# A change to a kernel

A Trainium2 kernel in Tile for eight cores. Each change is traced through the code before it is run; then its result is given, and at the end why.

## The inputs

From the reference program:

~~~python
D_MODEL = 1024
BATCH = 1
SEQ = 1024
DEPTH = 1
HEAD_DIM = 128
N_Q_HEADS = D_MODEL // HEAD_DIM
N_KV_HEADS = 2
D_ATTN = N_Q_HEADS * HEAD_DIM
D_KV = N_KV_HEADS * HEAD_DIM
WINDOW = 128
BLOCK = 128
ROPE_THETA = 10000.0
D_RNN = (5 * D_MODEL) // 4
RNN_BLOCK_W = 128
N_RNN_BLOCKS = D_RNN // RNN_BLOCK_W
CONV_W = 4
CONV_LEFT = 2
LRU_C = 8.0
N_DIRS = 2
ALPHA = (2.0 * DEPTH) ** 0.25
BETA = (8.0 * DEPTH) ** -0.25
LN_EPS = 1e-5
kernel_name = "hybrid_swa_rglru_deepnorm_encoder"
_drawn_inputs = setup_float32
def setup_float32(seed: int = 0) -> dict:
    key = jax.random.key(0)
    ks = jax.random.split(key, 20)
    total = 2 * D_ATTN + 2 * D_KV + 2 * D_RNN + 2 * D_MODEL
    f32 = jnp.float32
    x = jax.random.normal(ks[0], (BATCH, SEQ, D_MODEL), f32)
    col_scale = jnp.concatenate([
        jnp.ones((D_ATTN + D_KV,), f32),
        jnp.full((D_KV,), BETA, f32),
        jnp.ones((D_ATTN + 2 * D_RNN + 2 * D_MODEL,), f32)])
    w_in = jax.random.normal(ks[1], (DEPTH, D_MODEL, total), f32) * (D_MODEL ** -0.5) * col_scale
    b_in = 0.01 * jax.random.normal(ks[2], (DEPTH, total), f32)
    attn_sink = 0.5 * jax.random.normal(ks[3], (DEPTH, N_Q_HEADS), f32)
    conv_w = 0.5 * jax.random.normal(ks[4], (DEPTH, CONV_W, D_RNN), f32)
    conv_b = 0.01 * jax.random.normal(ks[5], (DEPTH, D_RNN), f32)
    gshape = (DEPTH, N_DIRS, N_RNN_BLOCKS, RNN_BLOCK_W, RNN_BLOCK_W)
    lru_wa = jax.random.normal(ks[6], gshape, f32) * (RNN_BLOCK_W ** -0.5)
    lru_ba = 0.01 * jax.random.normal(ks[7], (DEPTH, N_DIRS, D_RNN), f32)
    lru_wx = jax.random.normal(ks[8], gshape, f32) * (RNN_BLOCK_W ** -0.5)
    lru_bx = 0.01 * jax.random.normal(ks[9], (DEPTH, N_DIRS, D_RNN), f32)
    a_c = jax.random.uniform(ks[10], (DEPTH, N_DIRS, D_RNN), f32, 0.9, 0.999)
    a0 = a_c ** (1.0 / LRU_C)
    lru_lambda = jnp.log(a0) - jnp.log1p(-a0)
    w_branch_attn = jax.random.normal(ks[11], (DEPTH, D_ATTN, D_MODEL), f32) * (D_ATTN ** -0.5) * BETA
    w_branch_rnn = jax.random.normal(ks[12], (DEPTH, D_RNN, D_MODEL), f32) * (D_RNN ** -0.5) * BETA
    w_out = jax.random.normal(ks[13], (DEPTH, D_MODEL, D_MODEL), f32) * (D_MODEL ** -0.5) * BETA
    b_out = 0.01 * jax.random.normal(ks[14], (DEPTH, D_MODEL), f32)
    ln_gain = 1.0 + 0.02 * jax.random.normal(ks[15], (DEPTH, D_MODEL), f32)
    ln_bias = 0.02 * jax.random.normal(ks[16], (DEPTH, D_MODEL), f32)
    return {"x": x, "w_in": w_in, "b_in": b_in, "attn_sink": attn_sink,
            "conv_w": conv_w, "conv_b": conv_b, "lru_wa": lru_wa, "lru_ba": lru_ba,
            "lru_wx": lru_wx, "lru_bx": lru_bx, "lru_lambda": lru_lambda,
            "w_branch_attn": w_branch_attn, "w_branch_rnn": w_branch_rnn,
            "w_out": w_out, "b_out": b_out, "ln_gain": ln_gain, "ln_bias": ln_bias}
def setup_float32(seed=0):
    import zlib
    import numpy as np
    out = dict(_drawn_inputs(seed))
    spreads = {}
    factors = {'b_in': 6.366,
     'attn_sink': 22.57,
     'conv_b': 5.991,
     'lru_ba': 200.0,
     'lru_bx': 64.0,
     'w_branch_attn': 8.0,
     'b_out': 6.85,
     'ln_gain': 23.453,
     'ln_bias': 23.418}
    for name, (base, spread) in spreads.items():
        noise = np.random.default_rng([zlib.crc32(name.encode()), seed]).standard_normal(out[name].shape)
        drawn = base * np.exp(spread * noise) if base else spread * noise
        out[name] = __import__('jax').numpy.asarray(drawn.astype(out[name].dtype))
    for name, factor in factors.items():
        out[name] = (out[name] * factor).astype(out[name].dtype)
    return out
def setup_inputs():
    return {k: jnp.asarray(v).astype(jnp.bfloat16) for k, v in setup_float32(0).items()}
~~~

## The kernel

This version passes the check below. Parts that the changes do not touch are left out, as marked.

~~~python
import numpy as np
import ml_dtypes
import concourse.bass as bass
import concourse.tile as tile
from concourse import mybir
from concourse.libnrt import PhysicalAddress
from concourse.replica_groups import get_dma_mask_from_physical, logical_to_physical_core_id
AF = mybir.ActivationFunctionType
ALU = mybir.AluOpType
BF = mybir.dt.bfloat16
F32 = mybir.dt.float32
ENG = mybir.EngineType
# ... lines 13 to 30 left out
def _tables():
# ... lines 32 to 67 left out
        small[g, :, 8:48] = mA.reshape(-1)
        small[g, :, 48:88] = cA.reshape(-1)
        small[g, :, 88:128] = mE.reshape(-1)
    ident = np.eye(128, dtype=np.float32)
    swap = np.roll(ident, 64, axis=1)
    sel = np.zeros((2, 128, NSEL), np.float32)
    for h in range(2):
        rows = [h * 4 + i for i in range(4)] + [8 + h] + [12 + h * 4 + i for i in range(4)]
        rows += [20 + h * 5 + i for i in range(5)] + [30 + h * 5 + i for i in range(5)] + list(range(56, 111))
        for c, r in enumerate(rows):
            sel[h, r, c] = 1.0
        brow = [10 + h] + [40 + h * 4 + i for i in range(4)] + [48 + h * 4 + i for i in range(4)]
        for c, r in enumerate(brow):
            if c == 0:
                sel[h, r, 80:208] = 1.0
            else:
                sel[h, r, 207 + c] = 1.0
    return rope, mask, small, np.stack([ident, swap]), sel
def kernel(tc: tile.TileContext, ins: dict, outs: list) -> None:
    nc = tc.nc
    bf = ml_dtypes.bfloat16
    rope_np, mask_np, small_np, mats_np, sel_np = _tables()
    rope_d = nc.inline_tensor(rope_np.astype(bf), name="ropetab")
    mask_d = nc.inline_tensor(mask_np.astype(bf), name="masktab")
    small_d = nc.inline_tensor(small_np, name="smalltab")
    mats_d = nc.inline_tensor(mats_np.astype(bf), name="matstab")
    sel_d = nc.inline_tensor(sel_np.astype(bf), name="seltab")
    out = outs[0]
    x = ins["x"]
    w_in = ins["w_in"]
    pid = nc.sync.partition_id()
    h = pid % 2
    g = pid // 2
    hp_ = nc.tensor.partition_id() % 2
    first = (hp_ * (-128)) + 128
    PS = bass.MemoryType.PSUM
    with tc.tile_pool(name="sb", bufs=1) as sb, tc.tile_pool(name="ps", bufs=6, space=PS) as ps, tc.tile_pool(name="tp", bufs=2, space=PS) as tpp, tc.tile_pool(name="wt", bufs=6) as wt_:
        ea_cm = tc.tile_pool(name="ea", bufs=1)
        ea = ea_cm.__enter__()
        mats = sb.tile([128, 2, 128], BF, name="mats")
        nc.scalar.dma_start(out=mats[:], in_=mats_d[:, :, :].rearrange("m p f -> p m f"))
        ident = mats[:, 0, :]
        swap = mats[:, 1, :]
        idf = sb.tile([128, 128], F32, name="idf")
        nc.vector.tensor_copy(idf[:], ident)
        prow = sb.tile([111, 128], BF, name="prow")
        nc.scalar.dma_start(out=prow[0:56, :], in_=ins["b_in"][0].rearrange("(r p) -> r p", p=128))
        nc.scalar.dma_start(out=prow[56:61, :], in_=ins["conv_b"][0].rearrange("(n p) -> n p", p=128))
        nc.scalar.dma_start(out=prow[61:81, :], in_=ins["conv_w"][0].rearrange("j (n p) -> (j n) p", p=128))
# ... lines 117 to 123 stand in the diff
        nc.sync.dma_start(out=xin[:, 0, :], in_=xs[bass.ds(lo, 128), :])
        hi = nc.s_assert_within(256 * g + 256 - (g > 2) * 128, 256, 896)
        nc.sync.dma_start(out=xin[:, 3, :], in_=xs[bass.ds(hi, 128), :])
        w3 = w_in[0].rearrange("(k p) c -> p k c", p=128)
        def wload(name, col0, width, off, pieces=1):
            t = wt_.tile([128, 8, width], BF, name=name, tag="w")
            st_ = 8 // pieces
            for i in range(pieces):
                nc.sync.dma_start(out=t[:, i * st_:(i + 1) * st_, :], in_=w3[:, i * st_:(i + 1) * st_, bass.ds(off + col0, width)])
            return t
        sel = sb.tile([128, NSEL], BF, name="sel")
        nc.sync.dma_start(out=sel[:], in_=sel_d[bass.ds(h, 1)].rearrange("o p f -> p (o f)"))
        wxr = wload("wxr", 2560, 640, h * 640, 2)
        small = sb.tile([128, 128], F32, name="small")
        nc.sync.dma_start(out=small[:], in_=small_d[bass.ds(g, 1), :, :].rearrange("o p f -> p (o f)"))
        wlru = ea.tile([128, 2, 2, 5, 128], BF, name="wlru")
        nc.sync.dma_start(out=wlru[:, 0], in_=ins["lru_wa"][0].rearrange("d n i j -> i d n j"))
        nc.sync.dma_start(out=wlru[:, 1], in_=ins["lru_wx"][0].rearrange("d n i j -> i d n j"))
        wkk = sb.tile([128, 8, 128], BF, name="wkk")
        nc.sync.dma_start(out=wkk[:], in_=w3[:, :, bass.ds(h * 128 + 1024, 128)])
        wv = sb.tile([128, 8, 128], BF, name="wv")
        nc.sync.dma_start(out=wv[:], in_=w3[:, :, bass.ds(h * 128 + 1280, 128)])
        wq = wload("wq", 0, 512, h * 512)
        rope = ea.tile([128, 2, 512], BF, name="rope")
        nc.sync.dma_start(out=rope[:], in_=rope_d[bass.ds(g, 1)].rearrange("o p a f -> p (o a) f"))
        wgr = wload("wgr", 3840, 640, h * 640)
        mask = sb.tile([128, 2, 384], BF, name="mask")
        nc.sync.dma_start(out=mask[:], in_=mask_d[bass.ds(g, 1)].rearrange("o p a f -> p (o a) f"))
        sink = sb.tile([128, 4], F32, name="sink")
        sinkb = sb.tile([128, 4], BF, name="sinkb")
        nc.scalar.dma_start(out=sinkb[:], in_=ins["attn_sink"][:, :].to_broadcast([128, 4]))
        wga = wload("wga", 1536, 512, h * 512)
        wma = wload("wma", 5120, 512, h * 512)
        wmr = wload("wmr", 6144, 512, h * 512)
        wba = wt_.tile([128, 4, 1024], BF, name="wba", tag="w")
        nc.sync.dma_start(out=wba[:], in_=ins["w_branch_attn"][0].rearrange("(k p) c -> p k c", p=128))
        wbr = wt_.tile([128, 5, 1024], BF, name="wbr", tag="w")
        nc.sync.dma_start(out=wbr[:], in_=ins["w_branch_rnn"][0].rearrange("(k p) c -> p k c", p=128))
        xres = sb.tile([128, 1024], BF, name="xres")
        nc.sync.dma_start(out=xres[:], in_=xs[bass.ds(pid * 128, 128), :])
        wo = []
        for c in range(2):
            t = wt_.tile([128, 8, 512], BF, name="wo%d" % c, tag="w")
            nc.sync.dma_start(out=t[:], in_=ins["w_out"][0].rearrange("(k p) c -> p k c", p=128)[:, :, c * 512:(c + 1) * 512])
            wo.append(t)
        gb = sb.tile([128, 3, 1024], BF, name="gb")
        nc.sync.dma_start(out=gb[:, 2, :], in_=ins["b_out"][:, :].to_broadcast([128, 1024]))
        nc.sync.dma_start(out=gb[:, 0, :], in_=ins["ln_gain"][:, :].to_broadcast([128, 1024]))
        nc.sync.dma_start(out=gb[:, 1, :], in_=ins["ln_bias"][:, :].to_broadcast([128, 1024]))
# ... lines 173 to 179 stand in the diff
        nc.gpsimd.memset(c16[:, 1:2], EPS)
        ones = sb.tile([111, 128], BF, name="ones")
        nc.gpsimd.memset(ones[:], 1.0)
        brow = sb.tile([111, 2, 512], BF, name="brow")
        for i in range(2):
# ... lines 185 to 192 stand in the diff
                pa = PhysicalAddress.from_phys(phys, node_id=arm.node_id_4)
                m = get_dma_mask_from_physical(arm.pa.phys, phys)
                cc.remote_dma(dst, src, remote_sem=sem, pid=pa.pnc, routing_id=pa.rid, dma_engine_mask=m)
                return bin(m).count("1")
            ms = tc.manual_schedule(engines={ENG.PE, ENG.Activation, ENG.DVE, ENG.Pool})
            ms.__enter__()
            xT = sb.tile([128, 8, 512], BF, name="xT")
            for b in (1, 2, 0, 3):
                pt = (tpp if b in (1, 2) else ps).tile([128, 8, 128], BF, name="pt", tag="pt" if b in (1, 2) else "acc")
                for k in range(8):
                    nc.tensor.transpose(pt[:, k, :], xin[:, b, k * 128:(k + 1) * 128], ident)
                if b in (1, 0):
                    nc.vector.tensor_copy(xT[:, :, b * 128:(b + 1) * 128], pt[:])
                else:
                    nc.scalar.copy(xT[:, :, b * 128:(b + 1) * 128], pt[:])
            pp = tpp.tile([128, 80], F32, name="pp", tag="pt")
            nc.tensor.matmul(pp[:], lhsT=prow[:, :], rhs=sel[0:111, 0:80], start=True, stop=True)
            par = sb.tile([128, 80], F32, name="par")
            nc.vector.tensor_copy(par[:], pp[:])
            lam = par[:, 64:74]
            n4 = sb.tile([128, 10], F32, name="n4")
            lt = sb.tile([128, 10], F32, name="lt")
            lr = sb.tile([128, 10], F32, name="lr")
# ... lines 216 to 222 stand in the diff
                    nc.vector.tensor_scalar(diag[:, c, :], ident, par[:, 24 + c:25 + c], None, op0=ALU.mult)
            phalf = sb.tile([128, 80], F32, name="phalf")
            bqs = sb.tile([128, 4], F32, name="bqs")
            nc.gpsimd.tensor_scalar(phalf[:], par[:], 0.5, None, op0=ALU.mult)
            nc.gpsimd.tensor_scalar(bqs[:], par[:, 0:4], SCALE, None, op0=ALU.mult)
            nc.gpsimd.tensor_scalar(lr[:], lam, -1.0, 0.0, op0=ALU.mult, op1=ALU.max)
            nc.gpsimd.tensor_add(lr[:], lr[:], lt[:])
            nc.gpsimd.tensor_scalar(n4[:], lr[:], -4.0, None, op0=ALU.mult)
            acc = [psum() for _ in range(5)]
            for k in range(4):
                for n in range(5):
                    nc.tensor.matmul(acc[n][:, 0:259], lhsT=wxr[:, k, n * 128:(n + 1) * 128], rhs=xT[:, k, 126:385], start=(k == 0), stop=False)
            xr = ea.tile([128, 5, 260], BF, name="xr")
            for n in range(5):
                for k in range(4, 8):
                    nc.tensor.matmul(acc[n][:, 0:259], lhsT=wxr[:, k, n * 128:(n + 1) * 128], rhs=xT[:, k, 126:385], start=False, stop=(k == 7))
                nc.vector.tensor_scalar(xr[:, n, 0:259], acc[n][:, 0:259], par[:, 9 + n:10 + n], None, op0=ALU.add)
                nc.vector.tensor_scalar(xr[:, n, 0:2], xr[:, n, 0:2], small[:, 0:1], None, op0=ALU.mult)
                nc.vector.tensor_scalar(xr[:, n, 258:259], xr[:, n, 258:259], small[:, 1:2], None, op0=ALU.mult)
            xc = ea.tile([128, 5, 256], BF, name="xc")
            for n in range(5):
                pc = psum()
# ... lines 245 to 267 stand in the diff
            qb_ = ea.tile([128, 4, 256], BF, name="qb")
            v = sb.tile([128, 4, 128], BF, name="v")
            hold = {}
            def k_proj():
# ... lines 272 to 281 stand in the diff
                nc.vector.tensor_mul(t2[:], pk2[:], rope[:, 1, :])
                nc.vector.tensor_add(kT[:], t1[:], t2[:])
            def v_proj():
                pv = psum()
                for b in range(4):
# ... lines 287 to 305 stand in the diff
                sinb = rope[:, 1:2, 128:384].to_broadcast([128, 2, 256])
                nc.vector.tensor_mul(t1[:].rearrange("p (a f) -> p a f", a=2), qb_[:, hp * 2:hp * 2 + 2, :], cosb)
                nc.vector.tensor_mul(t2[:].rearrange("p (a f) -> p a f", a=2), pq2[:].rearrange("p (a f) -> p a f", a=2), sinb)
# ... lines 309 to 366 stand in the diff
                pg = psum()
                for k in range(8):
                    nc.tensor.matmul(pg[:, 0:256], lhsT=wt[:, k, n * 128:(n + 1) * 128], rhs=xT[:, k, 128:384], start=(k == 0), stop=(k == 7))
                tg = (sgr if key[0] == "r" else sga)[:, n, :]
                zg = sb.tile([128, 256], BF, name="zg", tag="zg", bufs=9)
                nc.scalar.activation(tg, pg[:, 0:256], AF.Tanh, scale=0.5, bias=phalf[:, bcol:bcol + 1])
                nc.scalar.activation(zg[:], pg[:, 0:256], AF.Identity, bias=par[:, bcol:bcol + 1])
                hold[key] = (tg, zg)
            def silu_fin(key, dst, n):
                tg, zg = hold[key]
                nc.vector.scalar_tensor_tensor(dst[:, n, :], tg, 1.0, zg[:], op0=ALU.add, op1=ALU.mult)
            smine = sb.tile([128, 2, 2, 512], BF, name="smine")
            def sig(b, i):
                wt = (wma, wmr)[i]
                pm = psum()
# ... lines 382 to 388 stand in the diff
            atn = {}
            def scores(b):
                mx = lp.tile([128, 4], F32, name="mx", tag="mx", bufs=2)
                nm = lp.tile([128, 4], F32, name="nm", tag="nm", bufs=2)
                rs = lp.tile([128, 4], F32, name="rs", tag="rs", bufs=2)
                es = lp.tile([128, 4], F32, name="es", tag="es", bufs=2)
                p = lp.tile([128, 4, 384], BF, name="p", tag="p", bufs=2)
                for hd in range(4):
                    s_ = psum()
                    nc.tensor.matmul(s_[:, 0:384], lhsT=qT[:, hd, b * 128:(b + 1) * 128], rhs=kT[:, b * 128:b * 128 + 384], start=True, stop=True)
                    sm = lp.tile([128, 384], F32, name="sm", tag="sm", bufs=2)
# ... lines 400 to 416 stand in the diff
                    pt = tpp.tile([128, 4, 128], BF, name="ptp", tag="pt")
                    for hd in range(4):
                        nc.tensor.transpose(pt[:, hd, :], p[:, hd, kb * 128:(kb + 1) * 128], ident)
                    pT = lp.tile([128, 512], BF, name="pT", tag="pT", bufs=3)
                    nc.scalar.copy(pT[:], pt[:].rearrange("p a f -> p (a f)"))
                    pTs.append(pT)
                hold["po%d" % b] = (po, pTs)
            def attend2(b):
                po, pTs = hold["po%d" % b]
# ... lines 426 to 436 stand in the diff
                    for t in range(4):
                        to = 2 * t + r % 2
                        if to != r:
# ... lines 440 to 445 stand in the diff
                nc.vector.tensor_mul(af[:], prc[:, :, 0:10].rearrange("p s k -> p k s"), small[:, 8:48].rearrange("p (k s) -> p k s", s=4))
                nc.vector.tensor_add(af[:], af[:], small[:, 48:88].rearrange("p (k s) -> p k s", s=4))
                nc.vector.tensor_mul(ef[:], prc[:, :, 10:20].rearrange("p s k -> p k s"), small[:, 88:128].rearrange("p (k s) -> p k s", s=4))
                caf = ca[:].rearrange("p k s -> p (k s)")
                aff = af[:].rearrange("p k s -> p (k s)")
# ... lines 451 to 501 stand in the diff
            mAs = {}
            def branch_a(lb, c):
                off = first if lb == 0 else (first * (-1) + 128)
                pA = psum()
                for k in range(4):
                    nc.tensor.matmul(pA[:], lhsT=ag[:, k, bass.ds(off, 128)], rhs=wba[:, k, c * 512:(c + 1) * 512], start=(k == 0), stop=(k == 3))
                mA = lp.tile([128, 512], BF, name="mA", tag="mA", bufs=4)
                nc.vector.tensor_mul(mA[:], pA[:], smg[:, c, lb, 0, :])
                mAs[lb, c] = mA
            def branch_r(lb, c):
                off = first if lb == 0 else (first * (-1) + 128)
                pR = psum()
                for k in range(5):
                    nc.tensor.matmul(pR[:], lhsT=rT[:, k, bass.ds(off, 128)], rhs=wbr[:, k, c * 512:(c + 1) * 512], start=(k == 0), stop=(k == 4))
                mR = lp.tile([128, 512], BF, name="mR", tag="mR", bufs=2)
                nc.vector.tensor_mul(mR[:], pR[:], smg[:, c, lb, 1, :])
                nc.vector.tensor_add(mp[:, lb, c * 512:(c + 1) * 512], mAs[lb, c][:], mR[:])
            for lb in range(2):
                for c in range(2):
                    branch_a(lb, c)
            for c in range(2):
                branch_r(0, c)
            for arm in tc.SwitchCoreId([ENG.Pool], n=128):
                r = arm.logical % 8
                tot = send(arm, r ^ 1, mrx[:], mp[:, 0, :], s_x)
                cc.wait_inc(s_x, tot, acquire=[mrx[:]])
            for c in range(2):
                branch_r(1, c)
            mg = lp.tile([128, 1024], BF, name="mg")
            mT = lp.tile([128, 8, 128], BF, name="mT")
            pt = tpp.tile([128, 8, 128], BF, name="pt", tag="pt")
            for c in range(2):
                nc.vector.tensor_add(mg[:, c * 512:(c + 1) * 512], mrx[:, c * 512:(c + 1) * 512], mp[:, 1, c * 512:(c + 1) * 512])
                for k in range(4 * c, 4 * c + 4):
                    nc.tensor.transpose(pt[:, k, :], mg[:, k * 128:(k + 1) * 128], ident)
            nc.scalar.copy(mT[:, 0:4, :], pt[:, 0:4, :])
            nc.scalar.copy(mT[:, 4:8, :], pt[:, 4:8, :])
            z = lp.tile([128, 1024], F32, name="z")
            bn = lp.tile([128, 2, 6], F32, name="bn")
            for c in range(2):
                pz = psum()
                for k in range(8):
                    nc.tensor.matmul(pz[:], lhsT=mT[:, k, :], rhs=wo[c][:, k, :], start=(k == 0), stop=(k == 7))
                nc.vector.tensor_add(z[:, c * 512:(c + 1) * 512], xb[:, c * 512:(c + 1) * 512], pz[:])
                nc.vector.bn_stats(bn[:, c, :], z[:, c * 512:(c + 1) * 512])
            mv = lp.tile([128, 2], F32, name="mv")
            nc.vector.bn_aggr(mv[:], bn[:])
# ... lines 549 to 571 stand in the diff
~~~

## The check

Each version is built for the chip and then run in the instruction-level simulator with its race detector on. The run must end, and the outputs must be finite and agree with the reference within bounds. A version can fail by a data race, a semaphore race, a deadlock, NaN or inf, wrong values, a read of memory that it has not written, or a refusal by the build. The simulator fills memory that was never written with NaN and refuses most reads of bytes that still belong to an earlier tile. Tile gives a tile its slot at its first write; tiles of one tag take their slots in the order in which the code first writes them, while other ready work may be reordered; a deadlock over slots is found when the kernel is built.

## Change 1, to the kernel above

~~~diff
--- before.py
+++ after.py
@@ -117,7 +117,7 @@
         nc.scalar.dma_start(out=prow[81:91, :], in_=ins["lru_ba"][0].rearrange("d (n p) -> (d n) p", p=128))
         nc.scalar.dma_start(out=prow[91:101, :], in_=ins["lru_bx"][0].rearrange("d (n p) -> (d n) p", p=128))
         nc.scalar.dma_start(out=prow[101:111, :], in_=ins["lru_lambda"][0].rearrange("d (n p) -> (d n) p", p=128))
-        xin = ea.tile([128, 4, 1024], BF, name="xin")
+        xin = wt_.tile([128, 4, 1024], BF, name="xin", tag="w")
         xs = x[0]
         nc.sync.dma_start(out=xin[:, 1:3, :], in_=xs[bass.ds(256 * g, 256), :].rearrange("(b p) d -> p b d", p=128))
         lo = nc.s_assert_within((g > 0) * (256 * g - 128), 0, 640)
@@ -173,7 +173,7 @@
         rc = sb.tile([20, 4, 128], F32, name="rc")
         smg = sb.tile([128, 2, 2, 2, 512], BF, name="smg")
         mrx = sb.tile([128, 1024], BF, name="mrx")
-        ybuf = sb.tile([128, 8, 1024], BF, name="ybuf")
+        ybuf = sb.tile([128, 2, 8, 512], BF, name="ybuf")
         nc.gpsimd.memset(rc[:], 0.0)
         c16 = sb.tile([128, 2], F32, name="c16")
         nc.gpsimd.memset(c16[:, 0:1], 1.0 / 16.0)
@@ -185,8 +185,8 @@
             nc.gpsimd.tensor_mul(brow[:, i, :].rearrange("p (c f) -> p c f", c=4), prow[:, :].rearrange("p (o f) -> p o f", o=1).to_broadcast([111, 4, 128]), sel[0:111, 208 + i * 4:212 + i * 4].rearrange("p (c o) -> p c o", o=1).to_broadcast([111, 4, 128]))
         def psum():
             return ps.tile([128, 512], F32, name="acc", tag="acc")
-        with tc.collective(replica_groups=[list(range(8))], shared_outs=[rc[:], smg[:], mrx[:], ybuf[:]], sems=5) as cc:
-            s_c, s_m, s_x, s_y, s_z = cc.sems
+        with tc.collective(replica_groups=[list(range(8))], shared_outs=[rc[:], smg[:], mrx[:], ybuf[:]], sems=7) as cc:
+            s_c, s_m, s_x, *s_y = cc.sems
             def send(arm, to, dst, src, sem):
                 base = arm.logical - arm.logical % 8
                 phys = logical_to_physical_core_id(base + to, arm.node_id_4)
@@ -216,7 +216,7 @@
             nc.scalar.activation(lt[:], lam, AF.Abs)
             nc.scalar.activation(lt[:], lt[:], AF.Exp, scale=-1.0)
             nc.scalar.activation(lt[:], lt[:], AF.Ln, bias=1.0)
-            diag = ea.tile([128, 20, 128], BF, name="diag")
+            diag = ea.tile([128, 20, 128], BF, name="diag", tag="dq")
             for n in range(5):
                 for jj in range(4):
                     c = jj * 5 + n
@@ -245,23 +245,37 @@
                 for jj in range(4):
                     nc.tensor.matmul(pc[:, 0:256], lhsT=diag[:, jj * 5 + n, :], rhs=xr[:, n, jj:jj + 256], start=(jj == 0), stop=(jj == 3))
                 nc.scalar.activation(xc[:, n, :], pc[:, 0:256], AF.Identity, bias=par[:, 19 + n:20 + n])
-            st = sb.tile([128, 10], F32, name="st")
             a = sb.tile([128, 10, 256], F32, name="a")
+            pa = sb.tile([128, 10, 256], F32, name="pa")
             wu = sb.tile([128, 10, 256], BF, name="wu")
+            hl = sb.tile([128, 5, 256], BF, name="hl")
             a2 = ea.tile([128, 10, 256], F32, name="a2")
-            sq = ea.tile([128, 10, 256], BF, name="sq")
+            sq_ = ea.tile([128, 20, 128], BF, name="sq", tag="dq")
+            sq = sq_[:].rearrange("p (n a) f -> p n (a f)", a=2)
             cs = sb.tile([128, 20], F32, name="cs")
+            zero = sb.tile([128, 1], BF, name="zero")
+            nc.gpsimd.memset(zero[:], 0.0)
+            gts = {}
             def gate(d, n):
                 u = d * 5 + n
                 pg = psum()
                 nc.tensor.matmul(pg[:, 0:256], lhsT=wlru[:, 0, d, n, :], rhs=xc[:, n, :], start=True, stop=True)
                 nc.tensor.matmul(pg[:, 256:512], lhsT=wlru[:, 1, d, n, :], rhs=xc[:, n, :], start=True, stop=True)
                 tr = ea.tile([128, 256], F32, name="tr", tag="tr", bufs=3)
-                nc.scalar.activation(tr[:], pg[:, 0:256], AF.Tanh, scale=0.5, bias=phalf[:, 44 + u:45 + u], accum_out=st[:, u:u + 1])
+                nc.scalar.activation(tr[:], pg[:, 0:256], AF.Tanh, scale=0.5, bias=phalf[:, 44 + u:45 + u])
                 ti = ea.tile([128, 256], F32, name="ti", tag="ti", bufs=3)
                 nc.scalar.activation(ti[:], pg[:, 256:512], AF.Tanh, scale=0.5, bias=phalf[:, 54 + u:55 + u])
-                (nc.gpsimd if d == 0 else nc.vector).tensor_scalar(a[:, u, :], tr[:], 1.0, n4[:, u:u + 1], op0=ALU.add, op1=ALU.mult)
-                nc.vector.scalar_tensor_tensor(wu[:, u, :], ti[:], 1.0, xc[:, n, :], op0=ALU.add, op1=ALU.mult)
+                nc.gpsimd.tensor_scalar(a[:, u, :], tr[:], 1.0, n4[:, u:u + 1], op0=ALU.add, op1=ALU.mult)
+                gts[u] = ti
+            def gate_u(d, n):
+                u = d * 5 + n
+                nc.vector.scalar_tensor_tensor(wu[:, u, :], gts[u][:], 1.0, xc[:, n, :], op0=ALU.add, op1=ALU.mult)
+            def cumprod(u):
+                sl = slice(None) if u < 5 else slice(None, None, -1)
+                nc.vector.tensor_tensor_scan(pa[:, u, sl], a[:, u, sl], zero[:].to_broadcast([128, 256]), 1.0, op0=ALU.mult, op1=ALU.add)
+            def local_scan(u):
+                sl = slice(None) if u < 5 else slice(None, None, -1)
+                nc.vector.tensor_tensor_scan(a[:, u, sl], a[:, u, sl], wu[:, u, sl], 0.0, op0=ALU.mult, op1=ALU.add)
             kT = sb.tile([128, 512], BF, name="kT")
             qT = sb.tile([128, 4, 256], BF, name="qT")
             kb_ = ea.tile([128, 512], BF, name="kb")
@@ -272,10 +286,15 @@
                 pk = psum()
                 for k in range(8):
                     nc.tensor.matmul(pk[:], lhsT=wkk[:, k, :], rhs=xT[:, k, :], start=(k == 0), stop=(k == 7))
-                nc.vector.tensor_scalar(kb_[:], pk[:], par[:, 4:5], None, op0=ALU.add)
-            def k_rope():
+                hold["k"] = pk
+            def k_evac():
+                nc.vector.tensor_scalar(kb_[:], hold["k"][:], par[:, 4:5], None, op0=ALU.add)
+            def k_swap():
                 pk2 = psum()
                 nc.tensor.matmul(pk2[:], lhsT=swap, rhs=kb_[:], start=True, stop=True)
+                hold["k2"] = pk2
+            def k_rope():
+                pk2 = hold["k2"]
                 t1 = ea.tile([128, 512], BF, name="rt1", tag="rt1", bufs=2)
                 t2 = ea.tile([128, 512], BF, name="rt2", tag="rt2", bufs=2)
                 nc.vector.tensor_mul(t1[:], kb_[:], rope[:, 0, :])
@@ -287,19 +306,27 @@
                     for k in range(8):
                         nc.tensor.matmul(pv[:, b * 128:(b + 1) * 128], lhsT=xT[:, k, b * 128:(b + 1) * 128], rhs=wv[:, k, :], start=(k == 0), stop=False)
                     nc.tensor.matmul(pv[:, b * 128:(b + 1) * 128], lhsT=sel[0:111, 80:208], rhs=prow[:, :], start=False, stop=True)
-                nc.vector.tensor_scalar(v[:].rearrange("p b f -> p (b f)"), pv[:], 0.5, None, op0=ALU.mult)
+                hold["v"] = pv
+            def v_evac():
+                nc.vector.tensor_scalar(v[:].rearrange("p b f -> p (b f)"), hold["v"][:], 0.5, None, op0=ALU.mult)
             def q_proj(hp):
                 pq = psum()
                 for i in range(2):
                     hd = hp * 2 + i
                     for k in range(8):
                         nc.tensor.matmul(pq[:, i * 256:(i + 1) * 256], lhsT=wq[:, k, hd * 128:(hd + 1) * 128], rhs=xT[:, k, 128:384], start=(k == 0), stop=(k == 7))
+                hold["q%d" % hp] = pq
+            def q_evac(hp):
+                pq = hold["q%d" % hp]
                 for i in range(2):
                     hd = hp * 2 + i
                     nc.vector.tensor_scalar(qb_[:, hd, :], pq[:, i * 256:(i + 1) * 256], SCALE, bqs[:, hd:hd + 1], op0=ALU.mult, op1=ALU.add)
-            def q_rope(hp):
+            def q_swap(hp):
                 pq2 = psum()
                 nc.tensor.matmul(pq2[:], lhsT=swap, rhs=qb_[:, hp * 2:hp * 2 + 2, :], start=True, stop=True)
+                hold["p%d" % hp] = pq2
+            def q_rope(hp):
+                pq2 = hold["p%d" % hp]
                 t1 = ea.tile([128, 512], BF, name="rt1", tag="rt1", bufs=2)
                 t2 = ea.tile([128, 512], BF, name="rt2", tag="rt2", bufs=2)
                 cosb = rope[:, 0:1, 128:384].to_broadcast([128, 2, 256])
@@ -309,58 +336,68 @@
                 nc.vector.tensor_add(qT[:, hp * 2:hp * 2 + 2, :].rearrange("p a f -> p (a f)"), t1[:], t2[:])
             d0 = slice(0, 5)
             d1 = slice(5, 10)
-            def local_scan(d):
-                sl = (d0, d1)[d]
-                nc.vector.tensor_mul(wu[:, sl, :], sq[:, sl, :], wu[:, sl, :])
-                for n in range(5):
-                    u = d * 5 + n
-                    fo = sb.tile([128, 256], F32, name="fo", tag="fo", bufs=2)
-                    if d == 0:
-                        nc.vector.tensor_tensor_scan(fo[:], a[:, u, :], wu[:, u, :], 0.0, op0=ALU.mult, op1=ALU.add)
-                        nc.gpsimd.tensor_copy(cs[:, 10 + u:11 + u], fo[:, 255:256])
-                    else:
-                        nc.vector.tensor_tensor_scan(fo[:, ::-1], a[:, u, ::-1], wu[:, u, ::-1], 0.0, op0=ALU.mult, op1=ALU.add)
-                        nc.gpsimd.tensor_copy(cs[:, 10 + u:11 + u], fo[:, 0:1])
             for n in range(5):
                 gate(0, n)
             k_proj()
+            for n in range(4):
+                gate_u(0, n)
             gate(1, 0)
+            v_proj()
             gate(1, 1)
             nc.scalar.activation(a[:, d0, :], a[:, d0, :], AF.Exp)
-            nc.gpsimd.tensor_mul(a2[:, d0, :], a[:, d0, :], a[:, d0, :])
-            v_proj()
+            k_evac()
+            gate_u(0, 4)
+            k_swap()
             gate(1, 2)
+            gate_u(1, 0)
+            v_evac()
+            gate_u(1, 1)
+            q_proj(0)
             k_rope()
             gate(1, 3)
+            nc.gpsimd.tensor_mul(a2[:, d0, :], a[:, d0, :], a[:, d0, :])
+            gate_u(1, 2)
+            q_evac(0)
+            cumprod(0)
             gate(1, 4)
-            q_proj(0)
+            q_proj(1)
+            gate_u(1, 3)
+            gate_u(1, 4)
+            q_swap(0)
             nc.scalar.activation(a[:, d1, :], a[:, d1, :], AF.Exp)
+            nc.scalar.activation(a2[:, d1, :], a[:, d1, :], AF.Square)
             nc.vector.tensor_scalar(a2[:, d0, :], a2[:, d0, :], 1.0, -1.0 / 16.0, op0=ALU.min, op1=ALU.mult)
-            nc.gpsimd.tensor_scalar(st[:], st[:], 256.0, None, op0=ALU.add)
-            nc.gpsimd.tensor_mul(st[:], st[:], n4[:])
-            nc.scalar.activation(a2[:, d1, :], a[:, d1, :], AF.Square)
-            nc.scalar.activation(cs[:, 0:10], st[:], AF.Exp)
+            q_evac(1)
+            q_rope(0)
             nc.vector.tensor_scalar(a2[:, d1, :], a2[:, d1, :], 1.0, -1.0 / 16.0, op0=ALU.min, op1=ALU.mult)
-            q_rope(0)
-            q_proj(1)
             nc.scalar.activation(sq[:, d0, :], a2[:, d0, :], AF.Sqrt, bias=c16[:, 0:1])
             nc.scalar.activation(sq[:, d1, :], a2[:, d1, :], AF.Sqrt, bias=c16[:, 0:1])
-            q_rope(1)
-            local_scan(0)
-            local_scan(1)
-            pcs = tpp.tile([20, 128], F32, name="pcs", tag="pt")
-            nc.tensor.transpose(pcs[:], cs[:], idf[:])
-            csT = sb.tile([20, 128], F32, name="csT")
-            nc.vector.tensor_copy(csT[:], pcs[:])
-            for arm in tc.SwitchCoreId([ENG.Pool], n=128):
-                r = arm.logical % 8
-                for t in range(4):
-                    to = 2 * t + r % 2
-                    if to != r:
-                        send(arm, to, rc[:, r // 2, :], csT[:], s_c)
-            ea_cm.__exit__(None, None, None)
-            lp_cm = tc.tile_pool(name="lp", bufs=1)
-            lp = lp_cm.__enter__()
+            cumprod(1)
+            cumprod(2)
+            cumprod(3)
+            cumprod(4)
+            nc.vector.tensor_mul(wu[:, d0, :], sq[:, d0, :], wu[:, d0, :])
+            for u in range(5):
+                local_scan(u)
+            nc.vector.tensor_mul(wu[:, d1, :], sq[:, d1, :], wu[:, d1, :])
+            for u in range(5, 10):
+                cumprod(u)
+                local_scan(u)
+            nc.gpsimd.tensor_copy(cs[:, 0:5], pa[:, 0:5, 255])
+            nc.gpsimd.tensor_copy(cs[:, 10:15], a[:, 0:5, 255])
+            nc.vector.tensor_copy(cs[:, 5:10], pa[:, 5:10, 0])
+            nc.vector.tensor_copy(cs[:, 15:20], a[:, 5:10, 0])
+            def carry_send():
+                pcs = tpp.tile([20, 128], F32, name="pcs", tag="pt")
+                nc.tensor.transpose(pcs[:], cs[:], idf[:])
+                csT = sb.tile([20, 128], F32, name="csT")
+                nc.vector.tensor_copy(csT[:], pcs[:])
+                for arm in tc.SwitchCoreId([ENG.Pool], n=128):
+                    r = arm.logical % 8
+                    for t in range(4):
+                        to = 2 * t + r % 2
+                        if to != r:
+                            send(arm, to, rc[:, r // 2, :], csT[:], s_c)
             sgr = sb.tile([128, 5, 256], BF, name="sgr")
             sga = sb.tile([128, 4, 256], BF, name="sga")
             def silu_mm(wt, n, bcol, key):
@@ -382,7 +419,7 @@
                 for k in range(8):
                     nc.tensor.matmul(pm[:], lhsT=xT[:, k, (1 + b) * 128:(2 + b) * 128], rhs=wt[:, k, :], start=(k == 0), stop=False)
                 nc.tensor.matmul(pm[:], lhsT=ones[:], rhs=brow[:, i, :], start=False, stop=True)
-                tm = sb.tile([128, 512], BF, name="tm", tag="tm", bufs=2)
+                tm = lp.tile([128, 512], BF, name="tm", tag="tm", bufs=2)
                 nc.scalar.activation(tm[:], pm[:], AF.Tanh, scale=0.5)
                 nc.gpsimd.tensor_scalar(smine[:, b, i, :], tm[:], 0.5, 0.5, op0=ALU.mult, op1=ALU.add)
             ag = sb.tile([128, 4, 256], BF, name="ag")
@@ -400,17 +437,17 @@
                     nc.vector.tensor_tensor_reduce(out=sm[:], in0=s_[:, 0:384], in1=mask[:, b, :], scale=1.0, scalar=sink[:, hd:hd + 1], op0=ALU.add, op1=ALU.max, accum_out=mx[:, hd:hd + 1])
                     nc.vector.tensor_scalar(nm[:, hd:hd + 1], mx[:, hd:hd + 1], -1.0, None, op0=ALU.mult)
                     nc.scalar.activation(p[:, hd, :], sm[:], AF.Exp, bias=nm[:, hd:hd + 1], accum_out=rs[:, hd:hd + 1])
-                nc.gpsimd.tensor_add(es[:], sink[:], nm[:])
+                nc.vector.tensor_add(es[:], sink[:], nm[:])
                 nc.scalar.activation(es[:], es[:], AF.Exp)
-                nc.gpsimd.tensor_add(rs[:], rs[:], es[:])
-                atn[b] = (p, rs)
+                atn[b] = (p, rs, es)
             def norm(b):
-                p, rs = atn[b]
+                p, rs, es = atn[b]
+                nc.vector.tensor_add(rs[:], rs[:], es[:])
                 nc.vector.reciprocal(rs[:], rs[:])
                 for hd in range(4):
                     nc.vector.tensor_scalar(p[:, hd, :], p[:, hd, :], rs[:, hd:hd + 1], None, op0=ALU.mult)
             def attend(b):
-                p, rs = atn[b]
+                p, rs, es = atn[b]
                 po = psum()
                 pTs = []
                 for kb in range(3):
@@ -426,11 +463,7 @@
                 for kb in range(3):
                     nc.tensor.matmul(po[:], lhsT=v[:, b + kb, :], rhs=pTs[kb][:], start=(kb == 0), stop=(kb == 2))
                 nc.vector.tensor_mul(ag[:, :, b * 128:(b + 1) * 128], po[:].rearrange("p (a f) -> p a f", a=4), sga[:, :, b * 128:(b + 1) * 128])
-            ca = lp.tile([128, 10, 4], F32, name="ca")
-            rT = lp.tile([128, 5, 256], BF, name="rT")
-            def carries():
-                af = lp.tile([128, 10, 4], F32, name="af")
-                ef = lp.tile([128, 10, 4], F32, name="ef")
+            def carry_wait():
                 for arm in tc.SwitchCoreId([ENG.Pool], n=128):
                     r = arm.logical % 8
                     tot = 0
@@ -440,6 +473,9 @@
                             phys = logical_to_physical_core_id(arm.logical - r + to, arm.node_id_4)
                             tot += bin(get_dma_mask_from_physical(phys, arm.pa.phys)).count("1")
                     cc.wait_inc(s_c, tot, acquire=[rc[:]])
+            def carries():
+                af = lp.tile([128, 10, 4], F32, name="af")
+                ef = lp.tile([128, 10, 4], F32, name="ef")
                 prc = tpp.tile([128, 4, 20], F32, name="prc", tag="pt")
                 for t in range(4):
                     nc.tensor.transpose(prc[:, t, :], rc[:, t, :], idf[0:20, 0:20])
@@ -451,51 +487,72 @@
                 eff = ef[:].rearrange("p k s -> p (k s)")
                 nc.vector.tensor_tensor_scan(caf[:, 0:20], aff[:, 0:20], eff[:, 0:20], 0.0, op0=ALU.mult, op1=ALU.add)
                 nc.vector.tensor_tensor_scan(caf[:, 20:40][:, ::-1], aff[:, 20:40][:, ::-1], eff[:, 20:40][:, ::-1], 0.0, op0=ALU.mult, op1=ALU.add)
-            def full_scan(n):
-                hf = lp.tile([128, 256], BF, name="hf", tag="hf", bufs=3)
-                hb = lp.tile([128, 256], BF, name="hb", tag="hb", bufs=3)
-                nc.vector.tensor_tensor_scan(hf[:], a[:, n, :], wu[:, n, :], ca[:, n, 3:4], op0=ALU.mult, op1=ALU.add)
-                nc.vector.tensor_tensor_scan(hb[:, ::-1], a[:, 5 + n, ::-1], wu[:, 5 + n, ::-1], ca[:, 5 + n, 0:1], op0=ALU.mult, op1=ALU.add)
-                nc.gpsimd.tensor_add(hf[:], hf[:], hb[:])
-                nc.gpsimd.tensor_mul(rT[:, n, :], hf[:], sgr[:, n, :])
+            def correct(n):
+                hf = lp.tile([128, 256], BF, name="hf", tag="hf", bufs=2)
+                hb = lp.tile([128, 256], BF, name="hb", tag="hb", bufs=2)
+                nc.vector.scalar_tensor_tensor(hf[:], pa[:, n, :], ca[:, n, 3:4], hl[:, n, :], op0=ALU.mult, op1=ALU.add)
+                nc.vector.scalar_tensor_tensor(hb[:], pa[:, 5 + n, :], ca[:, 5 + n, 0:1], hf[:], op0=ALU.mult, op1=ALU.add)
+                nc.vector.tensor_mul(rT[:, n, :], hb[:], sgr[:, n, :])
+            def smg_send(b):
+                for arm in tc.SwitchCoreId([ENG.Pool], n=128):
+                    r = arm.logical % 8
+                    for to in (r, r ^ 1):
+                        lb = 0 if b != to % 2 else 1
+                        send(arm, to, smg[:, r % 2, lb].rearrange("p b c -> p (b c)"), smine[:, b].rearrange("p b c -> p (b c)"), s_m)
+            def smg_wait():
+                for arm in tc.SwitchCoreId([ENG.Pool], n=128):
+                    r = arm.logical % 8
+                    tot = 0
+                    for to in (r, r ^ 1):
+                        phys = logical_to_physical_core_id(arm.logical - r + to, arm.node_id_4)
+                        tot += 2 * bin(get_dma_mask_from_physical(phys, arm.pa.phys)).count("1")
+                    cc.wait_inc(s_m, tot, acquire=[smg[:]])
             nc.gpsimd.tensor_copy(sink[:], sinkb[:])
-            for n in range(5):
+            xb = sb.tile([128, 1024], F32, name="xb")
+            silu_mm(wgr, 0, 14, "r0")
+            q_swap(1)
+            silu_mm(wgr, 1, 15, "r1")
+            for n in range(2, 5):
                 silu_mm(wgr, n, 14 + n, "r%d" % n)
             for n in range(4):
                 silu_mm(wga, n, 5 + n, "a%d" % n)
+            q_rope(1)
+            ea_cm.__exit__(None, None, None)
+            lp_cm = tc.tile_pool(name="lp", bufs=1)
+            lp = lp_cm.__enter__()
+            ca = lp.tile([128, 10, 4], F32, name="ca")
+            rT = lp.tile([128, 5, 256], BF, name="rT")
+            sig(0, 0)
+            carry_send()
             for n in range(5):
                 silu_fin("r%d" % n, sgr, n)
             for n in range(4):
                 silu_fin("a%d" % n, sga, n)
-            sig(0, 0)
             sig(0, 1)
+            smg_send(0)
+            for n in range(5):
+                nc.gpsimd.tensor_add(hl[:, n, :], a[:, n, :], a[:, 5 + n, :])
             scores(0)
+            carry_wait()
+            sig(1, 0)
+            scores(1)
+            norm(0)
+            sig(1, 1)
             carries()
-            sig(1, 0)
-            norm(0)
-            scores(1)
-            full_scan(0)
-            sig(1, 1)
+            smg_send(1)
+            attend(0)
             norm(1)
-            attend(0)
             attend2(0)
-            full_scan(1)
+            correct(0)
             attend(1)
+            correct(1)
+            correct(2)
             attend2(1)
-            full_scan(2)
-            for arm in tc.SwitchCoreId([ENG.Pool], n=128):
-                r = arm.logical % 8
-                tot = 0
-                for to in (r, r ^ 1):
-                    for b in range(2):
-                        lb = 0 if b != to % 2 else 1
-                        tot += send(arm, to, smg[:, r % 2, lb].rearrange("p b c -> p (b c)"), smine[:, b].rearrange("p b c -> p (b c)"), s_m)
-                cc.wait_inc(s_m, tot, acquire=[smg[:]])
-            xb = lp.tile([128, 1024], F32, name="xb")
+            smg_wait()
+            correct(3)
+            correct(4)
             nc.gpsimd.tensor_scalar(xb[:], xres[:], ALPHA, None, op0=ALU.mult)
             nc.gpsimd.tensor_add(xb[:], xb[:], gb[:, 2, :])
-            full_scan(3)
-            full_scan(4)
             warm = lp.tile([128, 1], F32, name="warm")
             nc.scalar.activation(warm[:], c16[:, 0:1], AF.Sqrt)
             mp = lp.tile([128, 2, 1024], BF, name="mp")
@@ -549,23 +606,32 @@
             rstd = lp.tile([128, 2], F32, name="rstd")
             nc.scalar.activation(rstd[:, 0:1], mv[:, 1:2], AF.Sqrt, bias=c16[:, 1:2])
             nc.vector.reciprocal(rstd[:, 1:2], rstd[:, 0:1])
-            zn = lp.tile([128, 1024], BF, name="zn")
-            y = lp.tile([128, 1024], BF, name="y")
-            nc.vector.tensor_scalar(zn[:], z[:], mv[:, 0:1], rstd[:, 1:2], op0=ALU.subtract, op1=ALU.mult)
-            nc.vector.tensor_mul(zn[:], zn[:], gb[:, 0, :])
-            nc.vector.tensor_add(y[:], zn[:], gb[:, 1, :])
+            nmr = lp.tile([128, 1], F32, name="nmr")
+            nc.vector.tensor_scalar(nmr[:], mv[:, 0:1], rstd[:, 1:2], -1.0, op0=ALU.mult, op1=ALU.mult)
+            zn = [lp.tile([128, 512], BF, name="zn%d" % c) for c in range(2)]
+            y = [lp.tile([128, 512], BF, name="y%d" % c) for c in range(2)]
+            nc.scalar.activation(zn[1][:], z[:, 512:1024], AF.Identity, scale=rstd[:, 1:2], bias=nmr[:])
+            nc.vector.tensor_scalar(zn[0][:], z[:, 0:512], mv[:, 0:1], rstd[:, 1:2], op0=ALU.subtract, op1=ALU.mult)
+            for c in range(2):
+                nc.vector.tensor_mul(zn[c][:], zn[c][:], gb[:, 0, c * 512:(c + 1) * 512])
+                nc.vector.tensor_add(y[c][:], zn[c][:], gb[:, 1, c * 512:(c + 1) * 512])
+            o3 = out[0].rearrange("(r p) d -> p r d", p=128)
             for arm in tc.SwitchCoreId([ENG.Pool, ENG.SP], n=128):
                 r = arm.logical % 8
-                send(arm, 0, ybuf[:, r, :], y[:], s_y if r < 4 else s_z)
+                for c in range(2):
+                    if r != 0:
+                        send(arm, 0, ybuf[:, c, r, :], y[c][:], s_y[c + 2 * (r >= 4)])
                 if r == 0:
                     base = arm.logical
-                    o3 = out[0].rearrange("(r p) d -> p r d", p=128)
-                    for part, sem in ((0, s_y), (4, s_z)):
+                    cols = [slice(0, 512), slice(512, 1024)]
+                    for c in range(2):
+                        nc.sync.dma_start(out=o3[:, 0, cols[c]], in_=y[c][:])
+                    for c, lo_, hi_ in ((0, 1, 4), (1, 1, 4), (0, 4, 8), (1, 4, 8)):
                         tot = 0
-                        for t in range(part, part + 4):
+                        for t in range(lo_, hi_):
                             m = get_dma_mask_from_physical(logical_to_physical_core_id(base + t, arm.node_id_4), arm.pa.phys)
                             tot += bin(m).count("1")
-                        cc.wait_inc(sem, tot, acquire=[ybuf[:, part:part + 4, :]])
-                        nc.sync.dma_start(out=o3[:, part:part + 4, :], in_=ybuf[:, part:part + 4, :])
+                        cc.wait_inc(s_y[c + 2 * (lo_ == 4)], tot, acquire=[ybuf[:, c, lo_:hi_, :]])
+                        nc.sync.dma_start(out=o3[:, lo_:hi_, cols[c]], in_=ybuf[:, c, lo_:hi_, :])
             ms.__exit__(None, None, None)
             lp_cm.__exit__(None, None, None)
~~~

### Trace

1. Hunks in order.
 - xin moves from pool ea to wt_ tag "w" (6 slots).
 - ybuf becomes [128,2,8,512], the same 16384 bytes.
 - Seven semaphores; `*s_y` is a list of four.
 - diag and the new `sq_` share ea tag "dq" (1 slot).
 - New sb tiles pa, hl, zero; st and fo go; `gate` is split into gate and gate_u; cumprod and an in-place local_scan appear.
 - k, v, q split into proj, evac, swap and rope, with PSUM tiles kept in `hold`.
 - The order of the gate/scan section changes; carry_send, carry_wait, smg_send and smg_wait are split out.
 - tm moves to lp, xb to sb; es and rs adds move to DVE.
 - correct(n) replaces full_scan; ea closes later.
 - The tail splits zn, y and the gather by column half; core 0 stores its own y directly.

2. Tag "w". First writes on SP: xin, wxr, wq, wgr, wga, wma fill six slots; wmr takes xin's, wba wxr's, wbr wq's, wo0 wgr's, wo1 wga's. Can SP block on a load that the release needs?
 - xin is released by the transposes, which need xin and mats only.
 - wq goes after q_proj(1), wgr after silu r4, wga after a3; rope, mask, wlru, wkk and wv are issued before wmr.
 - xres and gb come after wbr and wo1, and are first read by Pool's xb, after all the silu matmuls. No cycle.

3. Space, in bytes, tiles rounded to 32 B.
 - sb: constants, parameters and loads through ones and brow 47136 (ybuf 16384, smg 8192, gb 6144 included); xT 8192; par, n4, lt, lr, phalf, bqs 864; a and pa 20480; wu 5120; hl 2560; cs, zero 128; kT, qT, v 4096; csT 512; sgr, sga 4608; zg 4608; smine 4096; ag 2048; xb 4096. Sum 108544.
 - wt_: 6 x 10240 = 61440.
 - ea: wlru 5120, rope 2048, dq 5120, xr 2624, xc 2560, a2 10240, tr and ti 6144, kb 1024, qb 2048, rt 4096 = 41024. Total 211008.
 - lp: statistics 256, p 6144, sm 3072, pT 3072, tm 2048, ca and rT 2720, af and ef 320, hf and hb 2048, warm 32, mp 4096, mA 4096, mR 2048, mg and mT 4096, z 4096, bn, mv, rstd, nmr 160, zn 2048, y 2048 = 42400. Total 212384.
 - The Trainium skill's SBUF page gives about 208 KiB. It fits with about 400 bytes left, the tightest number here. The earlier version's ea phase comes to about 211550 on the same count.

4. dq slot. `nc.scalar.activation(sq[:, d0, :], ...)` is sq_'s first write; it needs diag released. diag's last readers are the conv matmuls, ahead of every gate. [128,20,128] with a=2 gives [128,10,256], contiguous. Closed.

5. ti has 3 slots, yet gate(0,0..4) comes before gate_u(0,0) in the text. Does ACT hang on the fourth?
 - ti(0,3) needs gate_u(0,0) on DVE. DVE's earlier work is the xr evacuation, so gate_u(0,0) is next and needs only ti(0,0).
 - ti(0,4) needs gate_u(0,1), ti(1,0) gate_u(0,2), ti(1,1) gate_u(0,3).
 - ti(1,2) needs gate_u(0,4), behind k_evac; that needs K on PE, issued right after G04, before G10. K's slot needs no later ACT work.
 - ti(1,3) needs gate_u(1,0); ti(1,4) needs gate_u(1,1), behind v_evac, whose V comes before G11.
 - tr is freed by Pool in order. No cycle.

6. PSUM acc, 6 slots; PE order: G00-G04, K, G10, V, G11, K2, G12, Q0, G13, G14, Q1, P0, R0, P1, R1-R4, A0-A3.
 - At G14 the worst live set is V, K2, G12, Q0, G13, G14: six.
 - Q1 needs one free slot: v_evac, k_rope and the gate reads on ACT depend on nothing from Q1.
 - P1 stays live until q_rope(1) on DVE; the silu tiles run through the other slots, read by ACT only. zg has nine buffers for nine tiles. Closed.

7. Values of the scan.
 - cumprod: state = a*state + 0 from 1.0, so pa is the running product; column 255 (forward) or 0 (reversed) equals the old exp((sum+256)*n4).
 - All cumprods precede the local_scan that overwrites the same a row: 0 to 4 before the first local_scan; for u = 5 to 9 cumprod(u) directly before.
 - a2 d0 (Pool mul) and d1 (ACT Square) read a before that, feeding sq, which feeds wu, which local_scan reads.
 - In place: does out = a on in0 = a corrupt? Output and input have the same pattern and direction, so each element is read before its write; the Vector page's warning concerns partial overlap in 2-port modes.
 - cs[10:15] takes a[...,255], cs[15:20] a[...,0], after the scans. These match the old fo columns.
 - correct: hl + pa_f*ca_f + pa_b*ca_b is the linear expansion of both full scans. hl, hf, hb are bf16, an extra rounding of the order the old hf and hb had. Products may underflow to 0, without inf.

8. Semaphores and exchange.
 - s_c: carry_send precedes carry_wait on every core's Pool queue, and no `wait_inc` comes before carry_send.
 - s_m: each core gets b = 0 and 1 from itself and r^1. `tot += 2 * ...` over masks from `phys` to `arm.pa.phys` counts those four sends. One wait takes the full total. smine[:,0] is sent while sig(1,*) writes only smine[:,1].
 - Pool stalled in carry_wait: do PE or ACT need it? tm(1,0) and tm(1,1) reuse slots freed by Pool's sig(0,*) ops, issued before it. es and rs adds are now on DVE. Closed.
 - s_y: r = 1..3 use index c, r = 4..7 index c+2; waits (c,1,4) and (c,4,8) use the same index. Core 0 no longer sends, and t starts at 1, so the totals agree.

9. Pool ea to lp. ea closes after q_rope(1), the last ea access; qb_, rope and rt1 are last used there. lp is bound before sig(0,0) and scores call on it. `pa` inside send is that function's local, so the new tile is not shadowed.

10. Attention and tail.
 - pT: attend(0) takes 3, attend2(0) releases them before attend(1). rs and es have two allocations each on 2 buffers. po is first written in attend2.
 - norm adds es after its ACT Exp, tracked by tile.
 - nmr = mean*rstd*(-1); Identity with scale and bias [128,1] gives (z-mean)*rstd, operands the ScalarE page permits. Both halves of z are written before.
 - zn and y use distinct names per half. o3[:,0,cols] and y[c] are both [128,512]; ybuf[:,c,1:4,:] matches [128,3,512]. Rows 0, 1-3, 4-7 cover all eight.

11. Weighing. No suspicion led to a failure. Remaining risks are the margin of about 400 bytes and the in-place scan. The riskiest new access is local_scan overwriting a after cumprod has read it, closed by `cumprod(u)` directly ahead of `local_scan(u)` on the same engine with tracked tiles. The forecast is that the version passes.

Verdict before the run: it passes the check (chance of passing: 80 in 100).

### Result

The version passed the check.

## Why change 1 passed

A near version produced NaN or inf:

~~~text
concourse.bass_interp.WorkerFailure: Worker process crashed during simulation: 2 (exit code 1), 6 (exit code 1)
Worker 2 raised bass_rust.NonfiniteError: pa_417 has 1 nonfinite elements, 0.15625%
(The other workers' errors are in this exception's `raised`, and on stderr.)
~~~

From that version to this one:

~~~diff
--- before.py
+++ after.py
@@ -376,9 +376,9 @@
             cumprod(2)
             cumprod(3)
+            cumprod(4)
             nc.vector.tensor_mul(wu[:, d0, :], sq[:, d0, :], wu[:, d0, :])
             for u in range(5):
                 local_scan(u)
             nc.vector.tensor_mul(wu[:, d1, :], sq[:, d1, :], wu[:, d1, :])
-            cumprod(4)
             for u in range(5, 10):
                 cumprod(u)
~~~

The place that could break is the reuse of `a`: `local_scan(u)` writes its result back into `a[:, u, sl]`, destroying the decay factors that `cumprod(u)` needs. The rule comes from the code: every `cumprod(u)` must read its row before `local_scan(u)`. Here `cumprod(0)` to `cumprod(4)` all stand before `for u in range(5): local_scan(u)`, and rows 5 to 9 run `cumprod(u)` directly before `local_scan(u)`. So `pa` is a product of decay factors.

In the near version `cumprod(4)` stood after that loop. It then multiplied 256 hidden states of row 4 instead of decays. The accesses are ordered, so there is no race; the values are simply the wrong ones. Hidden states can exceed 1 in magnitude, and a running product of many of them can leave the fp32 range. The message fits: `pa_417 has 1 nonfinite elements`. It names the tile, not the row. One element at 0.15625% is one of 640, the 128 x 5 elements that a copy such as `cs[:, 0:5]` from `pa[:, 0:5, 255]` reads. The row is 4: `cumprod(4)` is the only moved line, and every other row of `pa` is computed as in the version that passed. Only workers 2 and 6 are named; the product depends on each core's data. Without the overflow, row 4 would still hold wrong carries (not run).

The trace in hindsight. Step 7 decided it: "All cumprods precede the local_scan that overwrites the same a row" is the property the near version loses. Step 11 named that access as the riskiest, but its "directly ahead" holds only for rows 5 to 9; for rows 0 to 4 other DVE work stands between. The byte sums of step 3 recount to 212384, with about 400 left, and the build settles that doubt.

Step 8 is false in "Pool stalled in carry_wait": `cc.wait_inc` without block_collective holds no engine, so the wait does not stand on the Pool queue either, as the s_c line has it. Later accesses to `rc` wait, first the PE transposes in `carries()`. Their peers' sends come from `carry_send()`, earlier in every core's program, so no cycle follows.

Step 7's claim that in place "each element is read before its write" rests on inference; the simulator run passed, and the chip was not run.

To carry over. When a scan is changed to write back over its own input, list every other reader of the old values in that row and check that each is issued before the overwriting scan; ordering by Tile rules out a race, not a read of the wrong values.
